# A change to a kernel

A Trainium2 kernel in Tile. Each change is traced through the code before it is run; then its result is given, and at the end why.

## The inputs

From the reference program:

~~~python
D_MODEL = 1024
BATCH = 1
SEQ = 256
DEPTH = 2
CHUNK = 64
MEM_LEN = 256
Q_BLOCK = 128
N_MIXERS = 2
DA_HEADS = 6
DA_HEAD_DIM = 64
DA_WIDTH = DA_HEADS * 2 * DA_HEAD_DIM
HG_HEADS = 6
HG_KEY_DIM = 128
HG_VAL_DIM = 128
HG_KEY_WIDTH = HG_HEADS * HG_KEY_DIM
HG_VAL_WIDTH = HG_HEADS * HG_VAL_DIM
MEM_HEADS = 4
MEM_HEAD_DIM = 64
MEM_WIDTH = MEM_HEADS * MEM_HEAD_DIM
MIX_WIDTH = DA_WIDTH + MEM_WIDTH
D_FF_DENSE = 2816
N_EXPERTS = 8
TOP_K = 2
D_FF_EXPERT = 3584
EPS = 1e-6
MASK_VALUE = -1e30
N_A = (DEPTH + 1) // 2
N_B = DEPTH // 2
F32 = jnp.float32
RET_HEADS = 4
RET_DK = 256
RET_DV = 512
RET_CHUNK = 128
MLA_HEADS = 8
MLA_NOPE = 128
MLA_ROPE = 64
MLA_V = 128
MLA_Q_RANK = 256
MLA_KV_RANK = 256
ATTN_Q_BLOCK = 128
MOBA_HEADS = 16
MOBA_DH = D_MODEL // MOBA_HEADS
MOBA_BLOCK = 256
MOBA_TOPK = 3
MOBA_Q_CHUNK = 32
ROPE_THETA = 10000.0
LN_EPS = 1e-5
RMS_EPS = 1e-6
NEG = -1e30
DN_ALPHA = (2.0 * DEPTH) ** 0.25
DN_BETA = (8.0 * DEPTH) ** -0.25
N_ODD = DEPTH // 2
def setup_inputs(seed=0):
    out = dict(first_inputs(seed))
    for name, value in second_inputs(seed + 1).items():
        if name != "x":
            out[name + "_2"] = value
    for name, value in third_inputs(seed + 2).items():
        if name != "x":
            out[name + "_3"] = value
    return out
def setup_inputs(seed=0):
    import zlib
    import numpy as np
    out = dict(_drawn_inputs(seed))
    spreads = {}
    factors = {'a_mem_norm': 8.0,
     'b_out_norm': 3.324,
     'b_mem_norm': 8.0,
     'q_norm_even_2': 8.0,
     'kv_norm_even_2': 8.0,
     'norm_post_3': 2.958,
     'mlstm_conv_b_3': 2.692}
    for name, (base, spread) in spreads.items():
        noise = np.random.default_rng([zlib.crc32(name.encode()), seed]).standard_normal(out[name].shape)
        drawn = base * np.exp(spread * noise) if base else spread * noise
        out[name] = __import__('jax').numpy.asarray(drawn.astype(out[name].dtype))
    for name, factor in factors.items():
        out[name] = (out[name] * factor).astype(out[name].dtype)
    return out
~~~

## The kernel

This version passes the check below. Parts that the changes do not touch are left out, as marked.

~~~python
import math
from contextlib import ExitStack
import numpy as np
import concourse.bass as bass
import concourse.tile as tile
from concourse import mybir
from concourse._compat import with_exitstack
F32 = mybir.dt.float32
FR = mybir.dt.float32r
BF = mybir.dt.bfloat16
I32 = mybir.dt.int32
U32 = mybir.dt.uint32
U8 = mybir.dt.uint8
AF = mybir.ActivationFunctionType
ALU = mybir.AluOpType
AX = mybir.AxisListType
MUL, ADD, SUB, MAX, MIN = ALU.mult, ALU.add, ALU.subtract, ALU.max, ALU.min
P = 128
S = 256
D = 1024
NEG = -1e30
def f32(a):
    return np.ascontiguousarray(a, dtype=np.float32)
def constants():
# ... lines 25 to 33 left out
    for h in (64, 32, 16, 8, 4, 2, 1):
# ... lines 35 to 37 left out
        second = (i % (2 * h)) >= h
        lo = np.where(second, ref, i)[None, :]
        hi = np.where(second, i, ref)[None, :]
        lev.append((s_ > lo) & (s_ <= hi))
        sel.append(((seg[:, None] == seg[None, :]) & ~second[:, None])[:, second])
    sel.append(np.eye(P) > 0)
    suffix = i[:, None] > i[None, :]
    prefix = i[:, None] <= i[None, :]
# ... lines 46 to 64 left out
class Kern:
    def __init__(self, ctx, tc, ins, cst, out):
        self.ctx, self.tc, self.nc = ctx, tc, tc.nc
        self.i, self.c, self.out = ins, cst, out
        nc = self.nc
        self.V, self.A, self.G, self.T = nc.vector, nc.scalar, nc.gpsimd, nc.tensor
        self.n = 0
        mk = lambda name, bufs, **k: ctx.enter_context(tc.tile_pool(name=name, bufs=bufs, **k))
        self.cp = mk("cp", 1)
        self.xp = mk("xp", 1)
        self.wp = mk("wp", 1)
        self.kp = mk("kp", 1)
        self.sm = mk("sm", 4)
        self.tp = mk("tp", 1)
        self.ps = mk("ps", 1, space=bass.MemoryType.PSUM)
        self.NRAW, self.NHI, self.NLO, self.NK, self.NW = 3, 3, 3, 4, 5
        self.XM = 1
        self.x = self.xp.tile([P, 2, D], F32, name="x")
        self.added, self.turn = (None, 0), 0
        self.later, self.pace, self.spreading = [], 0, False
        self.setup()
    def spread(self, n):
        if not self.spreading:
            self.spreading = True
            for _ in range(min(n, len(self.later))):
                self.later.pop(0)()
            self.spreading = False
    def nm(self, s="t"):
        self.n += 1
        return f"{s}{self.n}"
    def small(self, n, dtype=F32, tag=None):
        return self.sm.tile([P, n], dtype, name=self.nm("s"), tag=tag or f"s{n}", bufs=6)
    def w2(self, shape=(P, 512), dtype=F32, tag="w2", bufs=None):
        return self.tp.tile(list(shape), dtype, name=self.nm("w"), tag=tag, bufs=bufs or self.NW)
    def bank(self, tag, shape=(P, 512), dtype=F32):
        return self.ps.tile(list(shape), dtype, name=self.nm("p"), tag="mm" if tag == "mm" else "q", bufs=4)
    def load(self, dst, src, eng=None):
        (eng or self.nc.sync).dma_start(dst, src)
    def const(self, name, pool=None, shape=None, dtype=F32):
        t = (pool or self.cp).tile(list(shape or self.c[name].shape), dtype, name=self.nm("c"))
        self.load(t, self.c[name])
        return t
    def bcast(self, src, n, pool, eng=None):
        t = pool.tile([P, n], F32, name=self.nm("b"))
        self.load(t, bass.AP(tensor=src.tensor, offset=src.offset, ap=[[0, P], [1, n]]), eng)
        return t
    def setup(self):
        self.ident = self.const("ident")
        self.gains = {}
        self.mem = self.load_mem()
    def load_mem(self):
        mem = self.big("kl", (P, 2, D))
        for m in range(2):
            self.load(mem[:, m], self.i["mem"][0, m * P:(m + 1) * P, :])
        return mem
    def columns(self, specs, pool=None):
        pool = pool or self.cp
        rows = 0
        groups, cur = [], []
        for key, ap, n in specs:
            if rows + n > P:
                groups.append(cur)
                cur, rows = [], 0
            cur.append((key, ap, n, rows))
            rows += n
        groups.append(cur)
        for g in groups:
            tot = g[-1][3] + g[-1][2]
# ... lines 133 to 137 left out
            t = pool.tile([P, tot], F32, name=self.nm("g"))
# ... lines 139 to 141 left out
    def rsq(self, v, scale=1.0, eps=0.0, mk=None):
        V = self.V
        n = v.shape[1]
        h, y, t = (mk() if mk else self.small(n, tag=f"r{n}") for _ in range(3))
        V.tensor_scalar(y, v, float(scale), float(eps), op0=MUL, op1=ADD)
        V.tensor_scalar(h, y, -0.5, None, op0=MUL)
        V.tensor_scalar(y.bitcast(I32), y.bitcast(I32), 1, None, op0=ALU.arith_shift_right)
        V.tensor_scalar(y.bitcast(I32), y.bitcast(I32), -1.0, float(0x5F3759DF), op0=MUL, op1=ADD)
        for _ in range(3):
            if n == 1:
                V.scalar_tensor_tensor(t, y, y, h, op0=MUL, op1=MUL)
            else:
                V.tensor_tensor(t, y, y, MUL)
                V.tensor_tensor(t, t, h, MUL)
            V.scalar_tensor_tensor(y, t, 1.5, y, op0=ADD, op1=MUL)
        return y
    def sumsq(self, x, w):
        ss = self.small(2)
        for m in range(2):
            junk = self.w2((P, w), BF)
            self.A.activation(junk, x[:, m, :w], AF.Square, accum_out=ss[:, m:m + 1])
        return ss
    def ktile(self):
        a = self.kp.tile([P, 8, S], FR, name=self.nm("kh"), tag="kh", bufs=self.NK)
        b = self.kp.tile([P, 8, S], FR, name=self.nm("kl"), tag="kl", bufs=self.NK)
        return a, b
    def big(self, which, shape, dtype=F32):
        return self.kp.tile(list(shape), dtype, name=self.nm("big"), tag=which, bufs=self.NK)
    def to_k(self, src, nk, kt, k0=0, gain=None, bias=None, scale=1.0):
        hi, lo = kt
        step = 1 if gain is not None else 2
        for k in range(0, nk, step):
            kk = min(step, nk - k)
            pt = self.bank("tp")
            pv = pt.rearrange("p (k t) -> p k t", t=S)
            for j in range(kk):
                for m in range(2):
                    self.T.transpose(pv[:, j, m * P:(m + 1) * P], src[:, m, (k + j) * P:(k + j + 1) * P], self.ident)
            h, l = hi[:, k0 + k:k0 + k + kk], lo[:, k0 + k:k0 + k + kk]
            if bias is not None:
                f = self.w2((P, S), tag="w1", bufs=2)
                if k % 2:
                    self.A.activation(f, pv[:, 0], AF.Identity, scale=gain[:, k:k + 1], bias=bias[:, k:k + 1])
                else:
                    self.V.tensor_scalar(f, pv[:, 0], gain[:, k:k + 1], bias[:, k:k + 1], op0=MUL, op1=ADD)
                self.A.activation(h[:, 0], f, AF.Copy)
                self.V.tensor_tensor(l[:, 0], f, h[:, 0].bitcast(F32), SUB)
            elif gain is not None:
                g = gain[:, k:k + 1]
                self.A.activation(h[:, 0], pv[:, 0], AF.Copy, scale=g)
                self.V.scalar_tensor_tensor(l[:, 0], pv[:, 0], g, h[:, 0].bitcast(F32), op0=MUL, op1=SUB)
            elif scale != 1.0:
                self.A.activation(h, pv[:, :kk], AF.Copy, scale=scale)
                self.V.scalar_tensor_tensor(l, pv[:, :kk], scale, h.bitcast(F32), op0=MUL, op1=SUB)
            else:
                self.A.activation(h, pv[:, :kk], AF.Copy)
                self.V.tensor_tensor(l, pv[:, :kk], h.bitcast(F32), SUB)
    def slot(self):
        pool, n = self.added
        self.turn = (self.turn + 1) % (self.NRAW + n)
        if self.turn < n:
            return pool.tile([P, 2048], F32, name=self.nm("raw"), tag="raw", bufs=n)
        return self.wp.tile([P, 2048], F32, name=self.nm("raw"), tag="raw", bufs=self.NRAW)
    def plain(self, parts, nk, w):
        raw = self.slot()
        rv = raw[:, :nk * w].rearrange("p (k c) -> p k c", k=nk)
        at = 0
        for ap in parts:
            wi = ap.shape[1]
            self.load(rv[:, :, at:at + wi], ap.rearrange("(k p) c -> p k c", p=P))
            at += wi
        return raw
    def weights(self, parts, nk, w):
        n = nk * w
        raw = self.plain(parts, nk, w)[:, :n]
        hi = self.wp.tile([P, 2048], FR, name=self.nm("whi"), tag="whi", bufs=self.NHI)[:, :n]
        lo = self.wp.tile([P, 2048], FR, name=self.nm("wlo"), tag="wlo", bufs=self.NLO)[:, :n]
        self.A.activation(hi, raw, AF.Copy)
        self.V.tensor_tensor(lo, raw, hi.bitcast(F32), SUB)
        self.spread(self.pace)
        return hi.rearrange("p (k c) -> p k c", k=nk), lo.rearrange("p (k c) -> p k c", k=nk)
    def linear(self, kts, nkt, parts, w, ms=((0, P), (P, P)), bias=None, k_first=0):
        out = [self.bank("mm") for _ in ms]
        step = max(1, min(nkt, 2048 // w))
        if bias is not None:
            for o, (a, n) in zip(out, ms):
                self.T.matmul(o[:n, :w], self.ones2[:, :n], bias, start=True, stop=False)
        for k0 in range(0, nkt, step):
            nk = min(step, nkt - k0)
            wh, wl = self.weights([ap[k0 * P:(k0 + nk) * P, :] for ap in parts], nk, w)
            for o, (a, n) in zip(out, ms):
                for k in range(nk):
                    kh, kl = kts[(k0 + k) // 8]
                    kk = (k0 + k) % 8
                    first, last = k0 + k == 0 and bias is None, k0 + k == nkt - 1
                    self.T.matmul(o[:n, :w], kh[:, kk, a:a + n], wh[:, k], start=first, stop=False)
                    self.T.matmul(o[:n, :w], kh[:, kk, a:a + n], wl[:, k], start=False, stop=False)
                    self.T.matmul(o[:n, :w], kl[:, kk, a:a + n], wh[:, k], start=False, stop=last)
        return out
    def linear_fm(self, kt, ap):
        wh, wl = self.weights([ap], 8, S)
        o = self.bank("mm", (P, 2, S))
        for b in range(2):
            sl = slice(b * P, (b + 1) * P)
            for k in range(8):
                self.T.matmul(o[:, b], wh[:, k, sl], kt[0][:, k], start=(k == 0), stop=False)
                self.T.matmul(o[:, b], wh[:, k, sl], kt[1][:, k], start=False, stop=False)
                self.T.matmul(o[:, b], wl[:, k, sl], kt[0][:, k], start=False, stop=(k == 7))
        return o
    def split_bias(self):
        b = self.w2((120, 124))
        hi = self.w2((120, 124), FR, tag="w1", bufs=2)
        self.load(b, self.i["b_in_3"][0].rearrange("(r c) -> r c", r=120))
        self.V.tensor_copy(hi, b)
        self.V.tensor_tensor(b, b, hi.bitcast(F32), SUB)
        dp = self.ctx.enter_context(self.tc.tile_pool(name="dp", bufs=1, space=bass.MemoryType.DRAM))
        self.brow = dp.tile([2, 14880], F32, name="brow")
        self.load(self.brow[0].rearrange("(r c) -> r c", r=120), hi.bitcast(F32))
        self.load(self.brow[1].rearrange("(r c) -> r c", r=120), b)
    def bias_rows(self, cols):
        r = self.p3.tile([2, 512], FR, name=self.nm("br"), tag="br", bufs=2)
        at = 0
        for c, w in cols:
            self.load(r[:, at:at + w].bitcast(F32), self.brow[:, c:c + w])
            at += w
        return r[:, :at]
    def residual(self, kts, nkt, W):
        for n in range(2):
            o = self.linear(kts, nkt, [W[:, n * 512:(n + 1) * 512]], 512)
            for m in range(2):
                xs = self.x[:, m, n * 512:(n + 1) * 512]
                self.V.tensor_tensor(xs, xs, o[m], ADD)
    def softmax_rows(self, s, G, p, sums):
        nb = self.small(G)
        self.V.tensor_reduce(nb, s, AX.X, MAX, negate=True)
        for g in range(G):
            self.A.activation(p[:, g], s[:, g], AF.Exp, bias=nb[:, g:g + 1], accum_out=sums[:, g:g + 1])
    def causal(self, m, heads, po, dv, sums):
        nk = P * (m + 1)
        G = 512 // nk
        T = self.T
        for h0 in range(0, len(heads), G):
            hs = heads[h0:h0 + G]
            n = len(hs)
            s = self.bank("at", (P, G, nk))
            for j, (qk, _) in enumerate(hs):
                for i, (q, k) in enumerate(qk):
                    T.matmul(s[:, j], q[:, m * P:(m + 1) * P], k[:, :nk], start=(i == 0), stop=False)
                T.matmul(s[:, j, m * P:], self.identb, self.causal_b, start=False, stop=True)
            p = self.w2((P, G, nk))
            self.softmax_rows(s[:, :n], n, p, sums[:, h0:h0 + n])
            pT = self.transposed([p[:, j, k * P:(k + 1) * P] for j in range(n) for k in range(m + 1)])
# ... lines 294 to 318 left out
    def transposed(self, blocks, eng=None, bufs=None, tag="w2"):
        pt = self.bank("tp", (P, 4, P))
        for j, b in enumerate(blocks):
            self.T.transpose(pt[:, j], b, self.ident)
        t = self.w2((P, 4, P), tag=tag, bufs=bufs)
        n = len(blocks)
        if eng == "A":
            self.A.activation(t[:, :n], pt[:, :n], AF.Copy)
        else:
            self.V.tensor_copy(t[:, :n], pt[:, :n])
        return t
    def mem_side(self, pool, gain, W):
        mem = self.mem or self.load_mem()
        self.mem = None
        r = self.rsq(self.sumsq(mem, D), 1.0 / D, 1e-6)
# ... lines 334 to 337 left out
        v = pool.tile([P, 2, S], F32, name=self.nm("mv"))
# ... lines 339 to 341 left out
        kT = pool.tile([P, 2, S], F32, name=self.nm("mkT"))
        self.fm(kk, 2, kT)
        return kT, v
    def fm(self, src, nb, dst, scale=None, offs=None):
        offs = offs or [b * P for b in range(nb)]
        for b0 in range(0, nb, 2):
            n = min(2, nb - b0)
            pt = self.bank("tp")
            pv = pt.rearrange("p (k t) -> p k t", t=S)
            for b in range(n):
                for m in range(2):
                    self.T.transpose(pv[:, b, m * P:(m + 1) * P], src[:, m, offs[b0 + b]:offs[b0 + b] + P], self.ident)
            if scale is None:
                self.V.tensor_copy(dst[:, b0:b0 + n], pv[:, :n])
            else:
                self.A.activation(dst[:, b0:b0 + n], pv[:, :n], AF.Copy, scale=scale)
    def block1_mix_a(self):
        I, V, A, T, tc = self.i, self.V, self.A, self.T, self.tc
        with tc.tile_pool(name=self.nm("pa"), bufs=1) as pool:
            W = I["a_w_in"][0]
            self.added = (pool, 1)
            kT_m, v_m = self.mem_side(pool, "a_mem_norm", I["a_w_mem_kv"][0])
            for m in range(2):
                self.load(self.x[:, m], I["x"][0, m * P:(m + 1) * P, :])
            dist = self.const("dist", pool)
            lv = pool.tile([P, 4, 64], F32, name="lamv")
# ... lines 368 to 375 left out
            neglam = pool.tile([P, 1], F32, name="neglam")
            V.tensor_tensor(neglam, le[:, 1:2], le[:, 0:1], SUB)
            V.tensor_scalar(neglam, neglam, -0.2, None, op0=ADD)
            sub = self.bcast(I["a_subln"], 128, pool)
# ... lines 380 to 387 left out
            qm = pool.tile([P, 2, S], F32, name=self.nm("qm"))
            for m in range(2):
                A.activation(qm[:, m], o[m][:, :S], AF.Copy, scale=rq[:, m:m + 1])
            qmT = pool.tile([P, 2, S], F32, name=self.nm("qmT"))
            self.fm(qm, 2, qmT)
            om = pool.tile([P, 2, S], F32, name=self.nm("om"))
            self.mem_attention(kT_m, v_m, qmT, om, 0)
            self.to_k(om, 2, ck, 6)
            for g in range(3):
                cat = pool.tile([P, 2, S], F32, name=self.nm("cat"), tag="cat", bufs=1)
                qk = [pool.tile([P, 2, S], F32, name=self.nm("qk"), tag=f"qk{j}", bufs=1) for j in range(2)]
                qkT = [pool.tile([P, 2, S], F32, name=self.nm("qkT"), tag=f"qkT{j}", bufs=2) for j in range(2)]
                v = pool.tile([P, 2, S], F32, name=self.nm("v"), tag="v", bufs=2)
                for j in range(3):
                    c0 = 768 * j + S * g
                    o = self.linear([xk], 8, [W[:, c0:c0 + S]], S)
                    t = v if j == 2 else qk[j]
                    for m in range(2):
                        A.activation(t[:, m], o[m][:, :S], AF.Copy, scale=(rq if j == 0 else rstd)[:, m:m + 1])
                    if j < 2:
                        self.fm(qk[j], 2, qkT[j])
                qT, kT = qkT
                for m in range(2):
                    nk = P * (m + 1)
                    sb = self.big("kh" if m == 0 else "kl", (P, 2, 2, S))
                    for j in range(2):
                        s = self.bank("at", (P, 2, S))
                        sl = slice(64 * j, 64 * j + 64)
                        for h in range(2):
                            T.matmul(s[:, h, :nk], qT[sl, h, m * P:(m + 1) * P], kT[sl, h, :nk], start=True, stop=True)
                        for h in range(2):
                            slope = 2.0 ** (-8.0 * (2 * g + h + 1) / 6)
                            V.scalar_tensor_tensor(sb[:, h, j, :nk], dist[:, m, :nk], -slope, s[:, h, :nk],
                                                   op0=MUL, op1=ADD)
                    po = self.bank("at")
                    r0 = self.small(2, tag="r0")
                    nb, sums = self.small(4), self.small(4)
                    for h in range(2):
                        V.tensor_reduce(nb[:, 2 * h:2 * h + 2], sb[:, h, :, :nk], AX.X, MAX, negate=True)
                        for j in range(2):
                            A.activation(sb[:, h, j, :nk], sb[:, h, j, :nk], AF.Exp, bias=nb[:, 2 * h + j:2 * h + j + 1],
                                         accum_out=sums[:, 2 * h + j:2 * h + j + 1])
                    r = self.small(4)
# ... lines 431 to 433 left out
                    for h in range(2):
                        cf = self.small(1)
                        V.scalar_tensor_tensor(cf, sums[:, 2 * h:2 * h + 1], neglam, r[:, 2 * h + 1:2 * h + 2],
                                               op0=MUL, op1=MUL)
                        V.scalar_tensor_tensor(aa[:, h, :nk], sb[:, h, 1, :nk], cf, sb[:, h, 0, :nk], op0=MUL, op1=ADD)
                    aT = self.transposed([aa[:, h, k * P:(k + 1) * P] for h in range(2) for k in range(m + 1)])
                    for h in range(2):
# ... lines 441 to 445 left out
            self.residual([ck], 8, I["a_w_out"][0])
            self.added = (None, 0)
    def head_rms(self, po, H, r0, gain, dst, gate=None):
        V, A = self.V, self.A
        ss = self.small(H)
        for h in range(H):
            junk = self.w2((P, P), BF, tag="w1", bufs=2)
            A.activation(junk, po[:, h * P:(h + 1) * P], AF.Square, accum_out=ss[:, h:h + 1])
        if r0 is not None:
            V.tensor_tensor(ss, ss, r0, MUL)
            V.tensor_tensor(ss, ss, r0, MUL)
        f = self.rsq(ss, 1.0 / P, 1e-6)
        if r0 is not None:
            V.tensor_tensor(f, f, r0, MUL)
        for h in range(H):
            V.scalar_tensor_tensor(dst[:, h * P:(h + 1) * P], po[:, h * P:(h + 1) * P], f[:, h:h + 1],
                                   gain if gate is None else gate[:, h * P:(h + 1) * P], op0=MUL, op1=MUL)
    def block1_dense(self):
        I, V, A = self.i, self.V, self.A
        W, Wd = I["dense_w_gate_up"][0], I["dense_w_down"][0]
        F = 2816
        xk = self.ktile()
        self.to_k(self.x, 8, xk, gain=self.gains["dense_norm"])
        rstd = self.rsq(self.sumsq(self.x, D), 1.0 / D, 1e-6)
        hk = [self.ktile() for _ in range(3)]
        with self.tc.tile_pool(name=self.nm("pd"), bufs=1) as pool:
            self.later, self.pace = self.adaptive(pool), 1
            self.swiglu([xk], W, F, rstd, hk, ((0, P), (P, P)))
            self.residual(hk, F // P, Wd)
            self.spread(len(self.later))
            self.pace = 0
    def swiglu(self, kts, W, F, rstd, hk, ms):
        V, A, T = self.V, self.A, self.T
        f = 0
        while f < F:
            w = min(512, F - f)
            nb = w // P
            go = self.linear(kts, 8, [W[:, f:f + w]], w, ms)
            uo = self.linear(kts, 8, [W[:, F + f:F + f + w]], w, ms)
            for m, (a, n) in enumerate(ms):
                sg = self.w2((P, 512))
                sc = 1.0 if rstd is None else rstd[:n, m:m + 1]
                A.activation(sg[:n, :w], go[m][:n, :w], AF.Silu, scale=sc)
                V.scalar_tensor_tensor(sg[:n, :w], uo[m][:n, :w], sc, sg[:n, :w], op0=MUL, op1=MUL)
                pt = self.bank("tp", (P, 4, P))
                for b in range(nb):
                    T.transpose(pt[:, b, :n], sg[:n, b * P:(b + 1) * P], self.ident[:n, :n])
                k0 = f // P
                b = 0
                while b < nb:
                    kt, kk = hk[(k0 + b) // 8], (k0 + b) % 8
                    e = min(nb - b, 8 - kk)
                    h, l = kt[0][:, kk:kk + e, a:a + n], kt[1][:, kk:kk + e, a:a + n]
                    A.activation(h, pt[:, b:b + e, :n], AF.Copy)
                    V.tensor_tensor(l, pt[:, b:b + e, :n], h.bitcast(F32), SUB)
                    b += e
            f += w
    def block1_mix_b(self):
        I, V, A, T, G, tc = self.i, self.V, self.A, self.T, self.G, self.tc
        with tc.tile_pool(name=self.nm("pb"), bufs=1) as pool:
            W = I["b_w_in"][0]
            stage = self.big("kh", (P, 2, 8, P))
            self.load(stage, self.c["levels"])
            levels = self.big("kl", (P, 2, 8, P), FR)
            V.tensor_copy(levels, stage)
            stage = self.big("kh", (P, 7 * 64 + P))
            self.load(stage, self.c["levsel"])
            levsel = pool.tile([P, 7 * 64 + P], U8, name="levsel")
# ... lines 514 to 534 left out
            qm = pool.tile([P, 2, S], F32, name=self.nm("qm"), tag="q")
# ... lines 536 to 539 left out
            V.scalar_tensor_tensor(kk, fz, 0.0, ln, op0=MAX, op1=ADD)
            V.scalar_tensor_tensor(fz, fz, 0.0, ln, op0=MIN, op1=SUB)
            A.activation(kk, kk, AF.Exp, scale=-1.0)
            fh = self.big("kh", (P, 2, 768), FR)
            fl = pool.tile([P, 2, 768], FR, name="fl")
            A.activation(fh, fz, AF.Copy)
            V.tensor_tensor(fl, fz, fh.bitcast(F32), SUB)
            qmT = pool.tile([P, 2, S], F32, name=self.nm("qmT"), tag="qT", bufs=2)
            self.fm(qm, 2, qmT)
            om = pool.tile([P, 2, S], F32, name=self.nm("om"), tag="cat")
            self.mem_attention(kT_m, v_m, qmT, om, 0)
            self.to_k(om, 2, ck, 6)
            for g in range(3):
                c0 = S * g
                q = pool.tile([P, 2, S], F32, name=self.nm("q"), tag="q", bufs=1)
                v = pool.tile([P, 2, S], F32, name=self.nm("v"), tag="v", bufs=2)
                gt = pool.tile([P, 2, S], F32, name=self.nm("gt"), tag="gt", bufs=1)
# ... lines 557 to 568 left out
                qT = pool.tile([P, 2, S], F32, name=self.nm("qT"), tag="qT", bufs=2)
                kT = pool.tile([P, 2, S], F32, name=self.nm("kT"), tag="kT", bufs=2)
                self.fm(q, 2, qT)
                self.fm(kk[:, :, c0:c0 + S], 2, kT)
                cat = pool.tile([P, 2, S], F32, name=self.nm("cat"), tag="cat", bufs=1)
                ats = []
                for h in range(2):
                    at = pool.tile([P, 3, P], F32, name=self.nm("at"), tag="at", bufs=2)
                    ats.append(at)
                    V.memset(at, 0.0)
                    fs = slice(c0 + h * P, c0 + (h + 1) * P)
                    for half in range(2):
                        e = pool.tile([P, 2, 4, P], F32, name=self.nm("e"), tag="e", bufs=2)
                        for m in range(2):
                            d = self.bank("at", (P, 4, P))
                            for f in (fh, fl):
                                T.matmul(d, f[:, m, fs], levels[:, m, 4 * half:4 * half + 4], start=f is fh, stop=f is fl)
                            A.activation(e[:, m], d, AF.Exp)
                        s = self.bank("at", (P, 2, 4, 64))
                        lv = range(4 * half, min(4 * half + 4, 7))
                        for l in lv:
                            w = 64 >> l
                            cut = lambda t: t.rearrange("p m (s a b) -> p m s a b", a=2, b=w)
                            el = e[:, :, l % 4]
                            ev, kv, qv = cut(el), cut(kT[:, h].rearrange("p (m t) -> p m t", m=2)), cut(qT[:, h].rearrange("p (m t) -> p m t", m=2))
# ... lines 594 to 613 left out
                for h, at in enumerate(ats):
                    hs = slice(h * P, (h + 1) * P)
                    T.matmul(po[0][:, hs], at[:, 0], v[:, 0, hs], start=True, stop=True)
                    T.matmul(po[1][:, hs], at[:, 2], v[:, 0, hs], start=True, stop=False)
                    T.matmul(po[1][:, hs], at[:, 1], v[:, 1, hs], start=False, stop=True)
                for m in range(2):
                    self.head_rms(po[m], 2, None, None, cat[:, m], gate=gt[:, m])
                self.to_k(cat, 2, ck, 2 * g)
            self.residual([ck], 8, I["b_w_out"][0])
    def moe(self):
        I, V, A, T, G, tc = self.i, self.V, self.A, self.T, self.G, self.tc
        E, F = 8, 3584
        with tc.tile_pool(name=self.nm("pe"), bufs=1) as pool:
            tri = self.const("tri", pool)
            iota = self.const("iota", pool)
            rt = pool.tile([P, 8, E], F32, name="router")
# ... lines 630 to 646 left out
            sel = pool.tile([P, 2, E], F32, name="sel")
            cmb = pool.tile([P, 2, E], F32, name="cmb")
            for m in range(2):
# ... lines 650 to 655 left out
                df, e2, pr = self.small(1), self.small(1), self.small(2)
                V.tensor_tensor(df, mx[:, 1:2], mx[:, 0:1], SUB)
                A.activation(e2, df, AF.Exp)
                V.tensor_scalar(pr[:, 0:1], e2, 1.0, None, op0=ADD)
# ... lines 660 to 667 left out
            rk = pool.tile([P, 2, E], F32, name="rank")
            pr = self.bank("tp")
            T.matmul(pr[:, :E], tri[:, 2], sel[:, 0], start=True, stop=True)
            T.matmul(pr[:, E:2 * E], tri[:, 3], sel[:, 0], start=True, stop=False)
            T.matmul(pr[:, E:2 * E], tri[:, 2], sel[:, 1], start=False, stop=True)
            V.tensor_copy(rk, pr[:, :2 * E].rearrange("p (m e) -> p m e", m=2))
            pc = self.bank("tp")
            for m in range(2):
                T.matmul(pc[:, :E], tri[:, 3], sel[:, m], start=(m == 0), stop=(m == 1))
            most, mi = self.small(1), self.small(1, I32, tag="most")
            V.tensor_reduce(most, pc[:, :E], AX.X, MAX)
            V.tensor_copy(mi, most)
            t = self.big("kh", (P, 2, D))
            th, tl = (pool.tile([P, 2, D], FR, name=self.nm("t")) for _ in range(2))
            for m in range(2):
                V.scalar_tensor_tensor(t[:, m], self.x[:, m], rstd[:, m:m + 1], gr, op0=MUL, op1=MUL)
                A.activation(th[:, m], t[:, m], AF.Copy)
                V.tensor_tensor(tl[:, m], t[:, m], th[:, m].bitcast(F32), SUB)
            self.moe_state = (pool, th, tl, sel, cmb, rk, iota)
            self.added = (pool, self.XM)
            n = self.nc.values_load(mi[0:1, 0:1], min_val=0, max_val=S)
            self.expert_slots(0)
            with tc.If(n > P):
                self.expert_slots(P)
            self.added = (None, 0)
    def gather(self, e, base, out):
        V, A, T = self.V, self.A, self.T
        pool, th, tl, sel, cmb, rk, iota = self.moe_state
        def places():
            g = pool.tile([P, 2, 2, P], FR, name=self.nm("g"), tag="g", bufs=2)
            for m in range(2):
                for j in range(2):
                    V.tensor_scalar(g[:, m, j], iota[:, base:base + P], rk[:, m, e + j:e + j + 1], sel[:, m, e + j:e + j + 1],
                                    op0=ALU.is_equal, op1=MUL)
            out["g"], out["x"] = g, self.ktile()
        def columns(k):
            g, (hi, lo) = out["g"], out["x"]
            pt = self.bank("tp", (P, 2, S))
            for j, t in enumerate((th, tl)):
                for m in range(2):
                    T.matmul(pt[:, j], t[:, m, k * P:(k + 1) * P], g[:, m].rearrange("p a b -> p (a b)"),
                             start=(m == 0), stop=(m == 1))
            A.activation(hi[:, k], pt[:, 0], AF.Copy)
            V.tensor_copy(lo[:, k], pt[:, 1])
        def back(j):
            gf = out["g"].bitcast(F32)
            pt = self.bank("tp", (P, 4, P))
            for m in range(2):
                T.transpose(pt[:, m], gf[:, m, j], self.ident)
            gT = pool.tile([P, 2, P], FR, name=self.nm("gT"), tag="gT", bufs=4)
            A.activation(gT, pt[:, :2], AF.Copy)
            pw = self.bank("tp")
            for m in range(2):
                T.matmul(pw[:, :1], gf[:, m, j], cmb[:, m, e + j:e + j + 1], start=(m == 0), stop=(m == 1))
            w = pool.tile([P, 1], F32, name=self.nm("ws"), tag="ws", bufs=4)
            V.tensor_copy(w, pw[:, :1])
            out["back", j] = gT, w
        return [places, *[lambda k=k: columns(k) for k in range(8)], *[lambda j=j: back(j) for j in range(2)]]
    def expert_slots(self, base):
        I, V, A, T, G = self.i, self.V, self.A, self.T, self.G
        E, F = 8, 3584
        got = {}
        for f in self.gather(0, base, got):
            f()
        for e in range(E):
            j = e % 2
            if j == 0:
                cur, got = got, {}
            elif e < E - 1:
                self.later += self.gather(e + 1, base, got)
            self.pace = 1
            W, Wd = I["moe_w_gate_up"][0, e], I["moe_w_down"][0, e]
            xk = tuple(t[:, :, j * P:(j + 1) * P] for t in cur["x"])
            gT, w = cur["back", j]
            hk = [self.ktile() for _ in range(2)]
            halves = [(a[:, :, s:s + P], b[:, :, s:s + P]) for a, b in hk for s in (0, P)]
            self.swiglu([xk], W, F, None, halves, ((0, P),))
            for n in range(2):
                o = self.linear(halves, F // P, [Wd[:, n * 512:(n + 1) * 512]], 512, ((0, P),))[0]
                yh, yl = self.w2(dtype=FR), self.w2(dtype=FR)
                A.activation(yh, o, AF.Copy, scale=w)
                V.scalar_tensor_tensor(yl, o, w, yh.bitcast(F32), op0=MUL, op1=SUB)
                def scatter(m, n=n, yh=yh, yl=yl, gT=gT):
                    o = self.bank("tp")
                    T.matmul(o, gT[:, m], yh, start=True, stop=False)
                    T.matmul(o, gT[:, m], yl, start=False, stop=True)
                    xs = self.x[:, m, n * 512:(n + 1) * 512]
                    V.tensor_tensor(xs, xs, o, ADD)
                self.later += [lambda m=m, f=scatter: f(m) for m in range(2)]
            if e == E - 1:
                self.spread(len(self.later))
        self.pace = 0
    def angles(self):
        I, V, A = self.i, self.V, self.A
        self.cos = self.bp.tile([P, 2, 160], F32, name="cos")
        self.sin = self.bp.tile([P, 2, 160], F32, name="sin")
# ... lines 764 to 788 left out
    def rotate(self, x1, x2, o1, o2, cos, sin, n, mk):
        V, G = self.V, self.G
        t1, t2 = (mk(self.w2((P, n))) for _ in range(2))
        V.tensor_tensor(t1, x1, cos, MUL)
        V.tensor_tensor(t2, x2, sin, MUL)
        V.tensor_tensor(o1, t1, t2, SUB)
        t3, t4 = (mk(self.w2((P, n))) for _ in range(2))
        V.tensor_tensor(t3, x2, cos, MUL)
        G.tensor_tensor(t4, x1, sin, MUL)
        V.tensor_tensor(o2, t3, t4, ADD)
    def gate(self, o, dst, scale):
        n = dst.shape[1]
        self.A.activation(dst, o, AF.Copy, scale=scale)
        th = self.w2((P, n))
        self.A.activation(th, dst, AF.Tanh, scale=0.5)
        self.V.scalar_tensor_tensor(dst, th, 1.0, dst, op0=ADD, op1=MUL)
    def block2_even(self):
        I, V, A, T, G, tc = self.i, self.V, self.A, self.T, self.G, self.tc
        W = I["w_in_even_2"][0]
        fn = self.big("kl", (P, D))
        self.load(fn, bass.AP(tensor=I["final_norm"].tensor, offset=I["final_norm"].offset, ap=[[0, P], [1, D]]))
        with tc.tile_pool(name=self.nm("pv"), bufs=1) as pool:
            f4 = lambda *sh: pool.tile([P, *sh], F32, name=self.nm("f"), tag="f4", bufs=6)
            f2 = lambda *sh: pool.tile([P, *sh], F32, name=self.nm("f"), tag="f2", bufs=4)
            xk = self.ktile()
            self.to_k(self.x, 8, xk, gain=self.gains["final_norm"])
            rstd = pool.tile([P, 2], F32, name="rstd")
# ... lines 816 to 826 left out
            for w in (384, 352, 352):
                o = self.linear([xk], 8, [W[:, at:at + w]], w)
                for m in range(2):
                    c = 64 if at == 6656 else 0
                    if c:
                        A.activation(kpe[:, m, 64:], o[m][:, :64], AF.Copy, scale=rstd[:, m:m + 1])
# ... lines 833 to 840 left out
            rl = pool.tile([P, 4], F32, name="rl")
# ... lines 842 to 849 left out
            self.rotate(kpe[:, :, 64:96], kpe[:, :, 96:128], kpe[:, :, 0:32], kpe[:, :, 32:64], cp, sp, 64,
                        lambda t: t.rearrange("p (m e) -> p m e", m=2))
            V.memset(kpe[:, :, 64:], 0.0)
            kpT = f2(1, S)
            self.fm(kpe, 1, kpT)
            ckc = self.ktile()
            for hf in range(2):
                q = pool.tile([P, 2, 768], F32, name=self.nm("q"), tag="q6", bufs=1)
# ... lines 858 to 870 left out
                qv = q.rearrange("p m (h e) -> p m h e", e=192)
                bc = lambda t: t.unsqueeze(2).to_broadcast([P, 2, 4, 32])
                self.rotate(qv[:, :, :, 128:160], qv[:, :, :, 160:192], qpe[:, :, :, 0:32], qpe[:, :, :, 32:64],
                            bc(cp), bc(sp), 256, lambda t: t.rearrange("p (m h e) -> p m h e", m=2, h=4))
                qT, kT, qpT = f4(4, S), f4(4, S), f4(4, S)
                self.fm(q, 4, qT, offs=[192 * h for h in range(4)])
# ... lines 877 to 879 left out
                for m in range(2):
                    heads = [([(qT[:, h], kT[:, h]), (qpT[:, h], kpT[:, 0])],
                              lambda k, h=h: kv[:, k, 256 * h + P:256 * (h + 1)]) for h in range(4)]
                    po = self.bank("at")
                    sums, r = self.small(4), self.small(4)
# ... lines 885 to 892 left out
            dec = pool.tile([P, 4, 2, P], F32, name="decay")
# ... lines 894 to 897 left out
            for h in range(4):
# ... lines 899 to 904 left out
                for m in range(2):
# ... lines 906 to 908 left out
                    self.rotate(pr[:, :, :, 0], pr[:, :, :, 1], ro[:, m, :, :P], ro[:, m, :, P:], cb, sb, S,
                                lambda t: t.rearrange("p (a e) -> p a e", a=2))
                qT, kT = f2(2, S), f2(2, S)
                rv = ro.rearrange("p m a e -> p m (a e)")
# ... lines 913 to 929 left out
                for m in range(2):
                    po = self.bank("at")
                    if m == 0:
                        T.matmul(po, a[:, 0], v[:, 0], start=True, stop=True)
                    else:
                        T.matmul(po, a[:, 1], v[:, 0], start=True, stop=False)
                        T.matmul(po, a[:, 2], v[:, 1], start=False, stop=True)
                    st, mv = self.small(6), self.small(2)
                    V.bn_stats(st, po)
# ... lines 939 to 948 left out
    def deep_residual(self, kts, nkt, W):
        alpha = 4.0 ** 0.25
        for n in range(2):
            o = self.linear(kts, nkt, [W[:, n * 512:(n + 1) * 512]], 512)
            for m in range(2):
                xs = self.x[:, m, n * 512:(n + 1) * 512]
                self.V.scalar_tensor_tensor(xs, xs, alpha, o[m], op0=MUL, op1=ADD)
    def post_norm(self, i, split=True):
        I, V = self.i, self.V
# ... lines 958 to 961 left out
        for m in range(2):
# ... lines 963 to 967 left out
            f = self.rsq(mv[:, 1:2], 1.0, 1e-5)
            V.scalar_tensor_tensor(xm, xm, mv[:, 0:1], gb[:, 0], op0=SUB, op1=MUL)
            V.scalar_tensor_tensor(xm, xm, f, gb[:, 1], op0=MUL, op1=ADD)
        if split:
            xk = self.ktile()
            self.to_k(self.x, 8, xk)
            return xk
    def block2_odd(self, xk):
        I, V, A, T, G, tc = self.i, self.V, self.A, self.T, self.G, self.tc
        W = I["w_in_odd_2"][0]
        with tc.tile_pool(name=self.nm("po"), bufs=1) as pool:
            f4 = lambda *sh: pool.tile([P, *sh], F32, name=self.nm("f"), tag="f4", bufs=6)
            qz = [pool.tile([P, 4, S], F32, name=f"qz{j}") for j in range(2)]
# ... lines 981 to 983 left out
            cp, sp = self.cos[:, :, 128:], self.sin[:, :, 128:]
            bc = lambda t: t.unsqueeze(2).to_broadcast([P, 2, 8, 32])
            for g in range(2):
                rot = []
                for j in range(2):
# ... lines 989 to 991 left out
                    for m in range(2):
                        A.activation(t[:, m], o[m], AF.Copy, scale=0.125 if j == 0 else 1.0)
                    tv = t.rearrange("p m (h e) -> p m h e", e=64)
                    rv = r.rearrange("p m (h e) -> p m h e", e=64)
                    self.rotate(tv[:, :, :, :32], tv[:, :, :, 32:], rv[:, :, :, :32], rv[:, :, :, 32:], bc(cp), bc(sp), 512,
                                lambda t: t.rearrange("p (m h e) -> p m h e", m=2, h=8))
                    rot.append(r)
                kT = f4(4, S)
                self.fm(rot[1], 4, kT)
# ... lines 1001 to 1016 left out
                for m in range(2):
                    heads = [([(qz[h % 2][:, h // 2], kT[:, h // 2])], lambda k, h=h: v[:, k, 64 * h:64 * (h + 1)])
                             for h in range(8)]
                    po = self.bank("at")
# ... lines 1021 to 1028 left out
            self.deep_residual([ck], 8, I["w_out_odd_2"][0])
        return self.post_norm(1, split=False)
    def early(self):
        I = self.i
        self.identb = self.cp.tile([P, P], BF, name="identb")
# ... lines 1034 to 1036 left out
        self.causal_b = self.cp.tile([P, P], BF, name="causalb")
        self.V.tensor_copy(self.causal_b, cz)
        self.ones2 = self.cp.tile([2, P], FR, name="ones2")
        self.V.memset(self.ones2.bitcast(F32), 1.0)
        b = I["b_in_3"][0]
        W = I["mlstm_conv_w_3"][0]
# ... lines 1043 to 1054 left out
    def adaptive(self, pool):
        I, V, T = self.i, self.V, self.T
        c = self.gains["c"]
        self.ada = self.bp.tile([P, 24], F32, name="ada")
        one = self.bp.tile([P, 1], F32, name="one")
        V.memset(one, 1.0)
        sums = {}
        def add(n, k):
            w = pool.tile([P, 2, D], F32, name=self.nm("wa"), tag="wa", bufs=2)
            self.load(w, I["w_ada_3"][0][k * P:(k + 2) * P, n * D:(n + 1) * D].rearrange("(k p) c -> p k c", p=P))
            if k == 0:
                sums[n] = pool.tile([P, D], F32, name=self.nm("sa"), tag="sa", bufs=2)
                V.tensor_scalar(sums[n], w[:, 0], c[:, 0:1], None, op0=MUL)
            for j in range(2):
                if k + j:
                    V.scalar_tensor_tensor(sums[n], w[:, j], c[:, k + j:k + j + 1], sums[n], op0=MUL, op1=ADD)
        def total(n):
            pt = self.bank("tp")
            for j in range(8):
                T.matmul(pt[:, j:j + 1], sums[n][:, j * P:(j + 1) * P], one, start=True, stop=True)
            ad = self.ada[:, 8 * n:8 * n + 8]
            V.tensor_tensor(ad, pt[:, :8], self.gains["b_ada"][:, 8 * n:8 * n + 8], ADD)
            if n == 1:
                V.scalar_tensor_tensor(ad, ad, 1.0, self.gains["norm_pre"], op0=ADD, op1=MUL)
            elif n == 2:
                V.tensor_tensor(ad, ad, self.gains["norm_post"], MUL)
        out = []
        for n in range(3):
            out += [lambda n=n, k=k: add(n, k) for k in range(0, 8, 2)] + [lambda n=n: total(n)]
        return out
    def tm(self, c0, w, more=()):
        I = self.i
        cols = [(c0, w), *more]
        bias = self.bias_rows(cols)
        return self.linear([self.hk], 8, [I["w_in_3"][0][:, a:a + n] for a, n in cols], sum(n for _, n in cols), bias=bias)
    def branch(self, i, yk, mk=None):
        I, V, A, G = self.i, self.V, self.A, self.G
# ... lines 1092 to 1106 left out
    def block3(self):
        I, V, A, T, tc = self.i, self.V, self.A, self.T, self.tc
# ... lines 1109 to 1116 left out
        with tc.tile_pool(name=self.nm("p3"), bufs=1) as self.p3:
# ... lines 1118 to 1160 left out
    def mlstm(self):
        I, V, A, T, G, pool = self.i, self.V, self.A, self.T, self.G, self.p3
        f4 = lambda *sh: pool.tile([P, *sh], F32, name=self.nm("f"), tag="f4", bufs=3)
        f2 = lambda *sh: pool.tile([P, *sh], F32, name=self.nm("f"), tag="f2", bufs=4)
        tri = pool.tile([P, 4, P], F32, name="tri3")
# ... lines 1166 to 1168 left out
        wt = pool.tile([P, 3, 4, P], F32, name="wt", tag="wt", bufs=1)
        em = pool.tile([P, 2, 4], F32, name="em")
        ci = pool.tile([P, 4, 259], F32, name="ci")
# ... lines 1172 to 1174 left out
        for h in range(4):
            gt, v = f2(2, S), f2(2, S)
            nq = pool.tile([P, S], F32, name=self.nm("nq"), tag="nq", bufs=2)
# ... lines 1178 to 1237 left out
    def mlstm_weights(self, o, tri, wt, em):
        V, A, T, pool = self.V, self.A, self.T, self.p3
        ig, lf, t = (pool.tile([P, 2, 4], F32, name=self.nm("ig")) for _ in range(3))
# ... lines 1241 to 1244 left out
        A.activation(t, t, AF.Exp, scale=-1.0)
        A.activation(t, t, AF.Ln, bias=1.0)
        V.scalar_tensor_tensor(lf, lf, 0.0, t, op0=MIN, op1=SUB)
# ... lines 1248 to 1252 left out
        bs = pool.tile([P, 4, 4], F32, name="bs")
        V.tensor_copy(bs, pb)
        c = pool.tile([P, 3, 4], F32, name="cs")
# ... lines 1256 to 1258 left out
        mx = pool.tile([P, 3, 4], F32, name="mxs")
# ... lines 1260 to 1275 left out
        A.activation(em, em, AF.Exp, scale=-1.0)
# ... lines 1277 to 1280 left out
    def conformer_in(self):
        I, V, A, G, pool = self.i, self.V, self.A, self.G, self.p3
        W = I["w_in_3"][0]
        bb, cb = self.gains["b_b"], self.gains["dw_b"]
        dw = pool.tile([P, 248], F32, name="dw")
        V.tensor_scalar(dw[:, :128], self.gains["dw0"], 0.5, None, op0=MUL)
        V.tensor_scalar(dw[:, 128:], self.gains["dw1"], 0.5, None, op0=MUL)
        hb = pool.tile([P, 8], F32, name="hb")
# ... lines 1289 to 1291 left out
        def tap(k, t):
            s, w = 30 - t, dw[:, 8 * t + k:8 * t + k + 1]
            if s == 0:
                V.tensor_scalar(u[:, k], ui[:, k], w, cb[:, k:k + 1], op0=MUL, op1=ADD)
            else:
                V.scalar_tensor_tensor(u[:, k, s:], ui[:, k, :S - s], w, u[:, k, s:], op0=MUL, op1=ADD)
# ... lines 1298 to 1308 left out
    def conformer_out(self, u):
        I, V, A, T = self.i, self.V, self.A, self.T
        W = I["w_in_3"][0]
# ... lines 1312 to 1347 left out
    def nsa_in(self):
        I, V, A, T, G, pool = self.i, self.V, self.A, self.T, self.G, self.p3
        W = I["w_in_3"][0]
        f4 = lambda *sh: pool.tile([P, *sh], F32, name=self.nm("f"), tag="f4", bufs=3)
        f2 = lambda *sh: pool.tile([P, *sh], F32, name=self.nm("f"), tag="f2", bufs=4)
        N = 15
# ... lines 1354 to 1356 left out
        for j in range(2):
# ... lines 1358 to 1376 left out
            w2 = pool.tile([P, 2, P], F32, name=self.nm("w2_"), tag="nq", bufs=2)
# ... lines 1378 to 1388 left out
            hT = pool.tile([P, 2, 30], F32, name=self.nm("hT"), tag="hT", bufs=2)
            V.tensor_scalar(hT, pt[:, :2, :30], 0.5, None, op0=MUL)
            pc = self.bank("tp")
            if j == 0:
                c = pool.tile([P, 30], F32, name="kcmp")
# ... lines 1394 to 1396 left out
            else:
                c = pool.tile([N, 2, P], F32, name="vcmp")
# ... lines 1399 to 1403 left out
        cqb = pool.tile([P, 8], F32, name="cqb")
# ... lines 1405 to 1422 left out
        ga = pool.tile([P, 2, 8, 3], F32, name="ga")
# ... lines 1424 to 1428 left out
    def nsa(self, kcmp, vcmp, qT, ks, v, ga):
        I, V, A, T, G, pool = self.i, self.V, self.A, self.T, self.G, self.p3
        f4 = lambda *sh: pool.tile([P, *sh], F32, name=self.nm("f"), tag="f4", bufs=3)
        N = 15
        cmask = pool.tile([P, 2, 2, 16], F32, name="cmask")
# ... lines 1434 to 1462 left out
        def full(g, m, hc, w):
            gsl = ga[:, m, 4 * g:4 * g + 4, :]
            heads = [([(qT[:, 4 * g + h], ks[w][:, g])],
                      lambda k: v[:, k, S * w + P * g:S * w + P * (g + 1)]) for h in range(4)]
            po = self.bank("at")
            sums, r = self.small(4), self.small(4)
            self.causal(m, heads, po, P, sums)
            V.reciprocal(r, sums)
            V.tensor_tensor(r, r, gsl[:, :, 1 + w], MUL)
            for h in range(4):
                hs = slice(h * P, (h + 1) * P)
                V.scalar_tensor_tensor(hc[:, m, hs], po[:, hs], r[:, h:h + 1], hc[:, m, hs], op0=MUL, op1=ADD)
        def gated(g, hc, z):
            for m in range(2):
                G.tensor_tensor(hc[:, m], hc[:, m], z[:, m], MUL)
            if g == 0:
                yk.append(self.ktile())
            self.to_k(hc, 4, yk[0], 4 * g, scale=0.5)
        for g in range(2):
            at = {}
            def first(g=g, at=at):
                at["hc"] = f4(2, 512)
                z = at["z"] = pool.tile([P, 2, 512], F32, name=self.nm("z"), tag="wt", bufs=1)
                o = self.tm(10784 + 512 * g, 512)
                for m in range(2):
                    A.activation(z[:, m], o[m], AF.Tanh, scale=0.5)
                    V.scalar_tensor_tensor(z[:, m], z[:, m], 1.0, o[m], op0=ADD, op1=MUL)
# ... lines 1490 to 1496 left out
    def start(self):
        I = self.i
        self.columns([("a_mem_norm", I["a_mem_norm"], 8), ("a_norm_mix", I["a_norm_mix"], 8)])
    def finish(self):
        self.load(self.out[0].rearrange("(m p) d -> p m d", p=P), self.x)
    def run(self, phases=None):
# ... lines 1503 to 1505 left out
        with tc.tile_pool(name="bp", bufs=1) as self.bp:
# ... lines 1507 to 1518 left out
            if do("3") and not do("d"):
                with tc.tile_pool(name="pd", bufs=1) as pool:
# ... lines 1521 to 1534 left out
_INS = ['x', 'mem', 'a_norm_mix', 'a_w_in', 'a_lam_q1', 'a_lam_k1', 'a_lam_q2', 'a_lam_k2', 'a_subln', 'a_mem_norm',
# ... lines 1536 to 1542 left out
@with_exitstack
def tile_three_blocks(ctx, tc, ins, consts, out):
    Kern(ctx, tc, ins, consts, out).run()
def kernel(**inputs):
# ... lines 1547 to 1550 left out
    def dram(name, a):
        arrays[name] = a
        return nc.dram_tensor(name, a.shape, mybir.dt.from_np(a.dtype), kind="ExternalInput").ap()
    ins = {n: dram(f"in_{n}_dram", np.ascontiguousarray(inputs[n])) for n in _INS}
    consts = {n: dram(f"const_{n}_dram", a) for n, a in constants().items()}
    out = nc.dram_tensor("out_0_dram", (1, S, D), F32, kind="ExternalOutput").ap()
# ... lines 1557 to 1561 left out
~~~

## The check

Each version is built for the chip and then run in the instruction-level simulator with its race detector on. The run must end, and the outputs must be finite and agree with the reference within bounds. A version can fail by a data race, a semaphore race, a deadlock, NaN or inf, wrong values, a read of memory that it has not written, or a refusal by the build. The simulator fills memory that was never written with NaN and refuses most reads of bytes that still belong to an earlier tile. Tile gives a tile its slot at its first write; tiles of one tag take their slots in the order in which the code first writes them, while other ready work may be reordered; a deadlock over slots is found when the kernel is built.

## Change 1, to the kernel above

~~~diff
--- before.py
+++ after.py
@@ -80,7 +80,7 @@
         self.NRAW, self.NHI, self.NLO, self.NK, self.NW = 3, 3, 3, 4, 5
         self.XM = 1
         self.x = self.xp.tile([P, 2, D], F32, name="x")
-        self.added, self.turn = (None, 0), 0
+        self.added, self.turn, self.ahead, self.only = (None, 0), 0, [], False
         self.later, self.pace, self.spreading = [], 0, False
         self.setup()
     def spread(self, n):
@@ -199,11 +199,11 @@
     def slot(self):
         pool, n = self.added
         self.turn = (self.turn + 1) % (self.NRAW + n)
-        if self.turn < n:
+        if self.turn < n or self.only:
             return pool.tile([P, 2048], F32, name=self.nm("raw"), tag="raw", bufs=n)
         return self.wp.tile([P, 2048], F32, name=self.nm("raw"), tag="raw", bufs=self.NRAW)
-    def plain(self, parts, nk, w):
-        raw = self.slot()
+    def plain(self, parts, nk, w, slot=None):
+        raw = slot if slot is not None else self.slot()
         rv = raw[:, :nk * w].rearrange("p (k c) -> p k c", k=nk)
         at = 0
         for ap in parts:
@@ -213,7 +213,7 @@
         return raw
     def weights(self, parts, nk, w):
         n = nk * w
-        raw = self.plain(parts, nk, w)[:, :n]
+        raw = (self.ahead.pop(0) if self.ahead else self.plain(parts, nk, w))[:, :n]
         hi = self.wp.tile([P, 2048], FR, name=self.nm("whi"), tag="whi", bufs=self.NHI)[:, :n]
         lo = self.wp.tile([P, 2048], FR, name=self.nm("wlo"), tag="wlo", bufs=self.NLO)[:, :n]
         self.A.activation(hi, raw, AF.Copy)
@@ -469,7 +469,8 @@
         rstd = self.rsq(self.sumsq(self.x, D), 1.0 / D, 1e-6)
         hk = [self.ktile() for _ in range(3)]
         with self.tc.tile_pool(name=self.nm("pd"), bufs=1) as pool:
-            self.later, self.pace = self.adaptive(pool), 1
+            self.later = [f for g in self.adaptive(pool) for f in (lambda: None, g)]
+            self.later, self.pace = [lambda: None] * 5 + self.later, 1
             self.swiglu([xk], W, F, rstd, hk, ((0, P), (P, P)))
             self.residual(hk, F // P, Wd)
             self.spread(len(self.later))
@@ -686,9 +687,16 @@
             self.moe_state = (pool, th, tl, sel, cmb, rk, iota)
             self.added = (pool, self.XM)
             n = self.nc.values_load(mi[0:1, 0:1], min_val=0, max_val=S)
-            self.expert_slots(0)
+            W = I["moe_w_gate_up"][0, 0]
+            ahead = [self.plain([W[k * P:(k + 4) * P, c:c + 512]], 4, 512,
+                                self.wp.tile([P, 2048], F32, name=self.nm("raw"), tag="raw", bufs=self.NRAW))
+                     for c, k in ((0, 0), (0, 4), (F, 0))]
+            self.only = True
             with tc.If(n > P):
                 self.expert_slots(P)
+            self.only = False
+            self.ahead = ahead
+            self.expert_slots(0)
             self.added = (None, 0)
     def gather(self, e, base, out):
         V, A, T = self.V, self.A, self.T
~~~

### Trace

1. Hunks, in order.
 - `__init__`: adds `self.ahead = []` and `self.only = False`.
 - `slot()`: `if self.turn < n or self.only` sends every raw tile to the added pool's tag `raw` while `only` is set.
 - `plain`: gains an optional `slot`, a raw tile [128, 2048] F32.
 - `weights`: pops a tile from `self.ahead` in place of a call to `plain`.
 - `block1_dense`: `self.later` gets five empty entries, then an empty entry before each entry of `adaptive`.
 - `moe`: three raw tiles in `wp` are loaded before the `If`; `expert_slots(P)` in the `If` now runs before `expert_slots(0)`, with `only` set during the branch.

2. New names. `self.ahead` and `self.only` are assigned before `self.setup()`, so no method meets a missing attribute. With `ahead` empty, `weights` calls `plain(parts, nk, w)`, whose `slot` is None, hence `self.slot()`. With `only` False the slot test is the former one. Phases outside `moe` keep their raw sequence, apart from the dense timing. The test is `slot is not None`, so no truth value of a tile is taken.

3. `slot()` with `only`. It is True only around the `If`, where `self.added = (pool, self.XM)` with XM = 1. So `pool` is the open `pe` pool and `bufs=n` is 1. Could `pool` be None there? `self.added = (None, 0)` comes after both calls, so no. This tag with one buffer already exists in the passing code, through `self.turn < n` when turn is 0 modulo 4. The three `ahead` tiles use the `wp` tag `raw` at `bufs=self.NRAW` = 3 and the same shape. No pool grows.

4. One raw buffer inside the branch: can it lock? A trip writes raw by DMA, then `self.A.activation(hi, raw, AF.Copy)` and `self.V.tensor_tensor(lo, raw, hi.bitcast(F32), SUB)` read it. Trip 2's DMA waits for those two reads. They need `whi` and `wlo` slots, freed by earlier matmuls, which need `mm` banks, the `kts` operands and earlier weights. No reader of trip 1 needs trip 2's raw tile, so a single buffer is only slower.

5. Which weights are preloaded? `W = I["moe_w_gate_up"][0, 0]` is expert 0, and `F` is 3584 in `moe`. Pairs (c, k): (0, 0), (0, 4), (F, 0). In `expert_slots(0)`, e = 0, `swiglu` starts at f = 0, w = 512. `linear` has step = min(8, 2048 // 512) = 4.
 - Call 1: gate columns 0:512, rows 0:512. Pops (0, 0).
 - Call 2: gate columns 0:512, rows 512:1024. Pops (0, 4): `W[4*P:8*P, 0:512]`.
 - Call 3: `W[:, F + f:F + f + w]`, rows 0:512. Pops (F, 0).
 - Call 4: up rows 512:1024. `ahead` is empty, so `plain` loads it.
 The layout in `plain` is `"(k p) c -> p k c"` with nk = 4, w = 512, and n = 2048 in `weights` is the whole tile. Contents and order agree.

6. Could anything else pop `ahead` first? It is set as `self.ahead = ahead` after the `If` is traced; during the branch it is `[]`. Then `expert_slots(0)` first runs `self.gather(0, base, got)`; `places`, `columns` and `back` use transposes and matmuls, never `weights`. Deferred entries (`gather` pieces and `scatter`) do not call it either. Call 1 above is therefore the first pop.

7. The slots of `wp` raw. The three tiles are first written before the branch; earlier raw tiles are read by instructions traced earlier, so their slots come free. Inside the branch nothing writes a `wp` raw tile, because `only` overrides the rotation. This is the place to ask about a deadlock: without `only`, the branch's first `wp` raw tile would wait on a tile read only after the branch. The line `if self.turn < n or self.only:` closes it. After the branch, call 4 takes either the pool slot, freed by the branch's last reads, or a `wp` slot freed by call 1's two reads, which wait on nothing later. `turn` may hold any residue; both choices proceed.

8. Other tiles live across the `If`. `th, tl, sel, cmb, rk, iota` sit in `pool` and are written before the branch. `t = self.big("kh", ...)` is read for the last time by the `tl` line before it. Do leftovers of `expert_slots(P)` leak into `expert_slots(0)`? At e = 7 `self.spread(len(self.later))` empties the list; `pace` is set to 0; `got` and `cur` are local. At odd e < 7 a gather is added for e + 1, and at e = 7 none is. No tile made only in the branch is read after it, so a skipped branch leaves no unwritten read.

9. Values under the new order. Both calls only add into `self.x` by `V.tensor_tensor(xs, xs, o, ADD)`. The gather reads `th` and `tl`, split from x before either call, so the second call does not read the altered x as expert input. `iota[:, base:base + P]` picks ranks 0..127 or 128..255, disjoint sets. The order changes only fp32 rounding.

10. DMAs in flight across the branch. The three loads are issued on `nc.sync` before the `If` and read on ScalarE and VectorE after it. The Trainium skill says a DMA's data has landed only at its full completion increment, and that shared semaphores with two DMAs in flight can mislead a wait. Here every wait is generated by Tile, for a tile written before and read after a conditional. No printed line sets a semaphore by hand, so none shows a mismatch; how the builder balances counts over a skipped branch is not visible and is left as residual risk.

11. `block1_dense`. The comprehension `for g in self.adaptive(pool) for f in (lambda: None, g)` calls `adaptive` once; its 15 entries become 30, plus 5 makes 35, in the former order. Weight calls: five blocks of 512 give 4 each, 20; the last has w = 256, step 8, 2 calls; the residual has 22 k-tiles, step 4, 6 calls twice, 12. Total 34, each popping one. One entry remains, `total(2)`, run by `self.spread(len(self.later))` inside the `with`. Real entries come at even positions from call 7 on.

12. Tags of those entries. `wa` has two buffers, each read by the `add` that writes it. `sa` has two: `sums[2]` first appears after `total(0)` and `total(1)` in the list, so its slot's reader precedes it. `total` takes a `q` bank inside `weights`, while `linear` holds only `mm` banks, and evacuates it at once. Its matmuls depend on VectorE sums and DMA, neither waiting on the current `linear`'s later matmuls. Operands are unchanged, so legality is too.

13. Partly omitted bodies (`moe`, `run`, `block3` and others) may call `plain` or read `ada`; the signature stays compatible, and `ada` is still complete before the `pd` pool closes in the printed path.

14. Weighing: no printed line leads to a fault. The riskiest new access is the ScalarE read of the first `ahead` tile after a branch that could have waited for its slot; `or self.only` keeps the branch off that tag. The remaining doubt is the builder's counting over a conditional with loads outstanding. The forecast is a pass.

Verdict before the run: it passes the check (chance of passing: 80 in 100).

### Result

The version passed the check.

## Why change 1 passed

A near version deadlocked:

~~~text
DeadlockException: Deadlock detected!
Tile raw2328_12386 (needed by I-12387, InstDMACopy from kernel.py::102) is waiting for a slot of tag 'raw' of pool 'wp' (bufs=3); all of that tag's slots are held by raw871_4915, raw872_4917, raw873_4919.
Tile whi899_5012 (needed by I-4921, BassTileConditionalBlock from kernel.py::702) is waiting for a slot of tag 'whi' of pool 'wp' (bufs=3); only 2 of that tag's slots are held (by whi866_4905, whi869_4911), but this control-flow block can't start until as many are free as its body uses.
If the tiles on a line above must be live at the same time, raise bufs= for their tag or give some of them another tag.
[cut]
~~~

From that version to this one (the hunks that bear on the fault; one other is left out):

~~~diff
--- before.py
+++ after.py
@@ -212,16 +212,11 @@
             at += wi
         return raw
-    def split(self, raw):
-        n = raw.shape[1]
+    def weights(self, parts, nk, w):
+        n = nk * w
+        raw = (self.ahead.pop(0) if self.ahead else self.plain(parts, nk, w))[:, :n]
         hi = self.wp.tile([P, 2048], FR, name=self.nm("whi"), tag="whi", bufs=self.NHI)[:, :n]
         lo = self.wp.tile([P, 2048], FR, name=self.nm("wlo"), tag="wlo", bufs=self.NLO)[:, :n]
-        a=self.A.activation(hi, raw, AF.Copy)
-        b=self.V.tensor_tensor(lo, raw, hi.bitcast(F32), SUB)
-        if 800<self.n<2400 and (self.n<920 or self.n>2315): print("SPLIT", self.n, a.ins.name, b.ins.name)
-        return hi, lo
-    def weights(self, parts, nk, w):
-        n = nk * w
-        got = self.ahead.pop(0) if self.ahead else self.plain(parts, nk, w)[:, :n]
-        hi, lo = got if isinstance(got, tuple) else self.split(got)
+        self.A.activation(hi, raw, AF.Copy)
+        self.V.tensor_tensor(lo, raw, hi.bitcast(F32), SUB)
         self.spread(self.pace)
         return hi.rearrange("p (k c) -> p k c", k=nk), lo.rearrange("p (k c) -> p k c", k=nk)
@@ -693,10 +689,7 @@
             n = self.nc.values_load(mi[0:1, 0:1], min_val=0, max_val=S)
             W = I["moe_w_gate_up"][0, 0]
-            ahead = []
-            for j in range(5):
-                c, k = 512 * (j // 4) + F * (j // 2 % 2), 4 * (j % 2)
-                raw = self.wp.tile([P, 2048], F32, name=self.nm("raw"), tag="raw", bufs=self.NRAW)
-                self.plain([W[k * P:(k + 4) * P, c:c + 512]], 4, 512, raw)
-                ahead.append(self.split(raw) if j < 2 else raw)
+            ahead = [self.plain([W[k * P:(k + 4) * P, c:c + 512]], 4, 512,
+                                self.wp.tile([P, 2048], F32, name=self.nm("raw"), tag="raw", bufs=self.NRAW))
+                     for c, k in ((0, 0), (0, 4), (F, 0))]
             self.only = True
             with tc.If(n > P):
~~~

The weak point is what stays held across `with tc.If(n > P):`. The near version's message states the rule: a control-flow block "can't start until as many are free as its body uses".

There, five expert-0 tiles were loaded ahead and `self.split(raw) if j < 2 else raw` split two of them before the branch. The ids fit: whi866 and whi869 are those two splits, and raw871, raw872, raw873 are the unsplit three. The splits' readers are matmuls after the branch, so two of the three `whi` slots stayed held and block I-4921 found one free. The body, which calls `weights` many times, was refused for whi899. The raw tiles could not be split to free their slots either, because later `whi` tiles are written after the body's, so raw2328 waited as well.

In this version `ahead` holds three raw tiles only, and `hi`/`lo` are made inside `weights` after the pop, so no `whi` or `wlo` tile is held for a reader behind the `If`. All three `wp` `raw` slots are held, but `if self.turn < n or self.only:` sends the body's raw tiles to `pe`'s one-buffer `raw` tag, so the body asks for no `wp` raw slot. Running without that override is not run; by the message's rule it would likely deadlock on `raw`.

On a chip. No chip run of this version is shown, and a pass in the simulator leaves that open.

The trace in hindsight. The forecast was right. Step 7 decided it: it asks about a deadlock on `wp` raw and closes it at `or self.only`. Step 4 treats `whi` and `wlo` as freed by earlier matmuls, which holds here, but no step states that the block needs all its slots free at once, nor checks that `ahead` holds no `whi` tile across the branch.

Step 11 is false in "Real entries come at even positions": five empty entries plus one put the first real entry at 7, then 9, and so on to 35, all odd. Its 34 pops and one leftover, `total(2)`, recount correctly.

Step 9's rank ranges rest on the left-out `constants` and `moe` lines. The result settles step 10's doubt only for the path that this run executed in the simulator.

To carry over. When tiles that the body does not use are prepared before a conditional and held for a reader behind it, count per tag the slots they hold and the slots the body uses; together they must fit `bufs`, since the block can't start until as many are free as its body uses.
